# A change to a kernel

A Trainium2 kernel in raw Bass. Each change is traced through the code before it is run; then its result is given, and at the end why.

## The inputs

From the reference program:

~~~python
D_MODEL = 1024
BATCH = 1
SEQ = 512
DEPTH = 1
D_INNER = 2 * D_MODEL
D_ATTN = D_INNER // 2
D_SSM = D_INNER - D_ATTN
SB_HEAD_DIM = 64
SB_HEADS = D_ATTN // SB_HEAD_DIM
SSM_HEAD_DIM = 64
SSM_HEADS = D_SSM // SSM_HEAD_DIM
SSM_GROUPS = 2
SSM_STATE = 128
CONV_WIDTH = 4
SSD_CHUNK = 128
Q_BLOCK = 128
NORM_EPS = 1e-6
D_XBC = D_SSM + 2 * SSM_GROUPS * SSM_STATE
D_PROJ = 4 * D_ATTN + D_XBC + SSM_HEADS + D_SSM
DT_MIN = 1e-3
DT_MAX = 1e-1
DEPTH_2 = 2
N_MIXERS = 2
RWKV_HEAD = 64
RWKV_HEADS = D_MODEL // RWKV_HEAD
DECAY_LORA = 64
AAA_LORA = 64
MV_LORA = 32
GATE_LORA = 160
GN_EPS = 64e-5
N_RWKV_BRANCHES = 6
ATT_HEADS = 16
QK_HEAD = 64
V_HEAD = 64
Q_LORA = 256
KV_LORA = 128
IDX_HEADS = 8
IDX_DIM = 64
TOPK_MAX = 256
DSA_IN = Q_LORA + KV_LORA + IDX_DIM + IDX_HEADS
REL_BUCKETS = 32
REL_MAX_DIST = 128
D_FF = 2816
CONV_W = 3
DN_ALPHA = (2 * DEPTH_2) ** 0.25
DN_BETA = (8 * DEPTH_2) ** -0.25
LN_EPS = 1e-5
_drawn_inputs = setup_inputs
def setup_inputs(seed=0):
    out = dict(first_inputs(seed))
    for name, value in second_inputs(seed + 1).items():
        if name != "x":
            out[name + "_2"] = value
    return out
def setup_inputs(seed=0):
    import zlib
    import numpy as np
    out = dict(_drawn_inputs(seed))
    spreads = {}
    factors = {'conv_b': 6.389,
     'd_skip': 3.56,
     'rwkv_w1_2': 4.648,
     'rwkv_w2_2': 4.692,
     'rwkv_a0_2': 5.624,
     'rwkv_k_k_2': 8.0,
     'rwkv_k_a_2': 4.902,
     'rwkv_lnx_g_2': 8.0,
     'rwkv_lnx_b_2': 8.0,
     'dsa_q_norm_g_2': 8.0,
     'dsa_kv_norm_g_2': 8.0,
     'dsa_kidx_g_2': 8.0,
     'dsa_kidx_b_2': 8.0,
     'ffn_conv_b_2': 6.081}
    for name, (base, spread) in spreads.items():
        noise = np.random.default_rng([zlib.crc32(name.encode()), seed]).standard_normal(out[name].shape)
        drawn = base * np.exp(spread * noise) if base else spread * noise
        out[name] = jnp.asarray(drawn.astype(out[name].dtype))
    for name, factor in factors.items():
        out[name] = (out[name] * factor).astype(out[name].dtype)
    return out
~~~

## The kernel

This version passes the check below. Parts that the changes do not touch are left out, as marked.

~~~python
import numpy as np
import concourse.bass as bass
from concourse import mybir
from contextlib import ExitStack
P = 128
T = 512
D = 1024
KT = D // P
NB = T // P
HD = 64
H = D // HD
D_SSM = 1024
# ... lines 13 to 27 left out
SB_N = 1280
# ... lines 29 to 33 left out
COL_AT = {}
_n = 0
for _name, _w in COLS:
    COL_AT[_name] = _n
    _n += _w
N_COLS = _n
MATS = ["ident", "ones", "head_ones", "lt", "le", "gt", "neg_ge", "neg_ones", "flip", "neg_after", "lt_le64", "first64", "pairs64_0",
        "pairs64_1", "pairs64_2", "ident64"]
MAT_AT = {m: i for i, m in enumerate(MATS)}
# ... lines 43 to 55 left out
    return np.concatenate([np.asarray(out[m], np.float32) for m in MATS], axis=1)
# ... lines 57 to 75 left out
def program(nc, A, out, stop=None, dump=None):
# ... lines 77 to 85 left out
    def sem(name):
        section.append(nc.alloc_semaphore(name))
        return section[-1]
# ... lines 89 to 92 left out
    with ctx:
        F = [sb(f"act{i}", [P, KT, T]) for i in range(5)]
        ring = sb("weight_ring", [P, RING, CHUNK])
        cols = sb("cols", [P, N_COLS])
        squares = sb("squares", [P, len(MATS) * P])
        small = sb("small", [P, 256])
        mod = sb("mod", [P, 24])
        stat = sb("stat", [P, 2, T])
# ... lines 101 to 117 left out
        PS = ctx.enter_context(nc.psum_tensor("banks", [P, 8, T], f32))
        late = sb("late", [P, SB_N])
        aux = sb("aux", [P, 3584])
        ctx.callback(give_up, 0)
        restore("first")
        def col(name, i):
            return cols[:, COL_AT[name] + i:COL_AT[name] + i + 1]
        def mat(name):
            return squares[:, MAT_AT[name] * P:MAT_AT[name] * P + P]
        def mat4(name):
            return mat(name).unsqueeze(1).to_broadcast([P, 4, P])
        plan = []
        def planned(array, n_tiles, k_tiles, n_cols=P):
            for n in n_tiles:
# ... lines 132 to 141 stand in the diff
        planned(A["w_out"], range(16), 8)
        planned(A["w_rkv"], range(24), 8)
        planned(A["w_w1"], range(1), 8, 64)
        planned(A["w_a1"], range(1), 8, 64)
        planned(A["w_g1"], range(2), 8, 80)
        planned(A["w_o"], range(8), 8)
        planned(A["up0"], [i + j * FT for i in range(FT) for j in range(2)], 8)
        planned(A["down0"], range(FT), 8)
        planned(A["d_in"], range(4), 8)
        planned(A["d_widx"], range(1), 8, 8)
        planned(A["d_uq"], range(8), 2)
        planned(A["d_qidx"], range(4), 2)
        planned(A["d_wo"], range(8), 8)
# ... lines 155 to 157 left out
        weight_used = nc.alloc_semaphore("weight_used")
        stored = nc.alloc_semaphore("out_stored")
        at = {"issued": 0, "used": 0, "ahead": 0}
        def next_chunk(pe):
            i = at["used"]
            pe.wait_ge(weight_loaded[i % RING], 16 * (i // RING + 1))
            at["used"] += 1
            at["ahead"] = max(0, at["ahead"] - 1)
            return ring[:, i % RING, :]
# ... lines 167 to 169 left out
                def _(pe):
                    for p in programs:
                        p["tensor"](pe)
                @block.vector
                def _(dve):
                    for p in programs:
                        p["vector"](dve)
                @block.scalar
                def _(act):
                    for p in programs:
                        p["scalar"](act)
                @block.sync
                def _(sp):
                    stream(sp)
        def gemm_program(name, n_tiles, k_tiles, rhs, evac, n_cols=P, prepare=None, rhs_ready=None):
            per = -(-k_tiles // 8)
            first = at["used"] + at["ahead"]
            at["ahead"] += per * n_tiles
            names = list(evac)
            taken = {e: sem(name + "_taken_by_" + e) for e in names}
            who = lambda n: names[n % len(names)]
            nth = lambda n: n // len(names) + 1
            prepared = sem(name + "_prepared") if prepare else None
            def tensor(pe):
                for n in range(n_tiles):
                    if n >= 4:
                        pe.wait_ge(taken[who(n - 4)], nth(n - 4))
                    for k in range(k_tiles):
# ... lines 198 to 205 left out
                        if k % 8 == 7 or k == k_tiles - 1:
                            mm.then_inc(weight_used, 1)
            def run(e, eng):
                for n in range(n_tiles):
                    if who(n) == e:
                        eng.wait_ge(weight_used, first + per * (n + 1))
                        evac[e](eng, n, PS[0:n_cols, n % 4, :]).then_inc(taken[e], 1)
# ... lines 213 to 224 left out
        def split_program(name, k_tiles, rhs, evac, prepare=None, rhs_ready=None):
            x_high, x_low, w_high, w_low = open_split(name, 7, 2)
            first = at["used"] + at["ahead"]
            at["ahead"] += k_tiles
            (e, take), = evac.items()
            xh_made, xl_made, wh_made, wl_made, prepared, complete = (
                sem(f"{name}_{n}") for n in ("x_high", "x_low", "w_high", "w_low", "prepared", "complete"))
            def tensor(pe):
                for k in range(k_tiles):
# ... lines 234 to 244 left out
                    mm.then_inc(weight_used, 1)
            def take_all(eng):
                for n in range(8):
                    if n < 7:
                        eng.wait_ge(complete, n + 1)
                    else:
                        eng.wait_ge(weight_used, first + k_tiles)
                    take(eng, n, PS[:, n, :])
            def scalar(act):
                for k in range(k_tiles):
                    i = first + k
                    act.wait_ge(weight_loaded[i % RING], 16 * (i // RING + 1))
                    if k >= 2:
                        act.wait_ge(weight_used, i - 1)
                    nc.scalar.copy(w_high[:, k % 2, :], ring[:, i % RING, :]).then_inc(wh_made, 1)
# ... lines 260 to 263 left out
                    nc.scalar.copy(x_high[:, k % 2, :], rhs(k)).then_inc(xh_made, 1)
                if e == "act":
                    take_all(act)
            def vector(dve):
                if prepare:
                    prepare(0).then_inc(prepared, 1)
                for k in range(k_tiles):
# ... lines 271 to 273 left out
                    nc.vector.tensor_tensor(w_low[:, k % 2, :], ring[:, (first + k) % RING, :], w_high[:, k % 2, :].bitcast(f32), ALU.subtract).then_inc(wl_made, 1)
# ... lines 275 to 279 left out
        def split_chain(name, *jobs):
            x_high, x_low, w_high, w_low = open_split(name, 7, 2)
            first = at["used"] + at["ahead"]
# ... lines 283 to 285 left out
            xh_made, xl_made, wh_made, wl_made, prepared, complete, taken = (
                sem(f"{name}_{n}") for n in ("x_high", "x_low", "w_high", "w_low", "prepared", "complete", "taken"))
            n_prepared = [sum(1 for job, _ in steps[:s + 1] if job.get("prepare")) for s in range(len(steps))]
            def tensor(pe):
                for s, (job, k) in enumerate(steps):
# ... lines 291 to 310 left out
                    mm.then_inc(weight_used, 1)
            def take_all(eng, g):
                for n in range(8):
                    if n < 7:
                        eng.wait_ge(complete, 7 * g + n + 1)
                    else:
                        eng.wait_ge(weight_used, first + begins[g + 1])
                    jobs[g]["take"](eng, n, PS[:, n, :]).then_inc(taken, 1)
            def scalar(act):
                for s, (job, k) in enumerate(steps):
                    i = first + s
                    act.wait_ge(weight_loaded[i % RING], 16 * (i // RING + 1))
                    if s >= 2:
                        act.wait_ge(weight_used, i - 1)
                    nc.scalar.copy(w_high[:, s % 2, :], ring[:, i % RING, :]).then_inc(wh_made, 1)
# ... lines 326 to 329 left out
                    nc.scalar.copy(x_high[:, s % 2, :], job["rhs"](k)).then_inc(xh_made, 1)
# ... lines 331 to 335 left out
            def vector(dve):
# ... lines 337 to 343 left out
                for s, (job, k) in enumerate(steps):
                    prepare(s + 1)
                    dve.wait_ge(wh_made, s + 1)
                    nc.vector.tensor_tensor(w_low[:, s % 2, :], ring[:, (first + s) % RING, :], w_high[:, s % 2, :].bitcast(f32), ALU.subtract).then_inc(wl_made, 1)
# ... lines 348 to 358 left out
        def stream(sp):
            while at["issued"] < min(len(plan), at["used"] + RING):
                i = at["issued"]
                src, w = plan[i]
                if i >= RING:
                    sp.wait_ge(weight_used, i - RING + 1)
                sp.dma_start(ring[:, i % RING, 0:w], src).then_inc(weight_loaded[i % RING], 16)
                at["issued"] += 1
        def norm_program(name, x, n_tiles, n_channels, eps, gain, write, centered=False, bias=None, scratch=None, turn=0):
            summed, squared, eps_set, fixed = sem(name + "_summed"), sem(name + "_squared"), sem(name + "_eps_set"), sem(name + "_fixed")
            centred, rooted, scaled, shifted = sem(name + "_centred"), sem(name + "_rooted"), sem(name + "_scaled"), sem(name + "_shifted")
            sq = scratch
            means, squares_sum, root, eps_col = PS[:, 4 + 2 * turn, :], PS[:, 5 + 2 * turn, :], stat[:, turn, :], small[:, 250 + turn:251 + turn]
            sums = 1 if centered else 0
            def tensor(pe):
                if centered:
                    for i in range(n_tiles):
                        mm = nc.tensor.matmul(means, mat("ones"), x(i), start=i == 0, stop=i == n_tiles - 1)
                    mm.then_inc(summed, 1)
                for i in range(n_tiles):
                    pe.wait_ge(squared, i + 1)
                    mm = nc.tensor.matmul(squares_sum, mat("ones"), sq(i), start=i == 0, stop=i == n_tiles - 1)
                mm.then_inc(summed, 1)
            def scalar(act):
                for i in range(n_tiles):
                    if centered:
                        act.wait_ge(centred, i + 1)
                    nc.scalar.activation(sq(i), x(i), ACT.Square, scale=n_channels ** -0.5).then_inc(squared, 1)
                act.wait_ge(eps_set, 1)
                act.wait_ge(summed, sums + 1)
                nc.scalar.activation(root, squares_sum, ACT.Abs_reciprocal_sqrt, bias=eps_col).then_inc(rooted, 1)
                if bias is not None:
                    for i in range(n_tiles):
                        act.wait_ge(scaled, i + 1)
                        nc.scalar.activation(write(i), write(i), ACT.Identity, bias=bias(i)).then_inc(shifted, 1)
            def vector(dve):
                nc.vector.memset(eps_col, eps).then_inc(eps_set, 1)
                if centered:
                    dve.wait_ge(summed, 1)
                    for i in range(n_tiles):
                        nc.vector.scalar_tensor_tensor(out=x(i), in0=means, scalar=-1.0 / n_channels, in1=x(i),
                                                       op0=ALU.mult, op1=ALU.add).then_inc(centred, 1)
                dve.wait_ge(rooted, 1)
                fix = stat[:, 1 - turn, :]
                nc.vector.scalar_tensor_tensor(out=fix, in0=squares_sum, scalar=eps_col, in1=root, op0=ALU.add, op1=ALU.mult).then_inc(fixed, 1)
                dve.wait_ge(fixed, 1)
                nc.vector.scalar_tensor_tensor(out=fix, in0=fix, scalar=-0.5, in1=root, op0=ALU.mult, op1=ALU.mult).then_inc(fixed, 1)
                dve.wait_ge(fixed, 2)
                nc.vector.scalar_tensor_tensor(out=root, in0=fix, scalar=1.5, in1=root, op0=ALU.add, op1=ALU.mult).then_inc(fixed, 1)
                dve.wait_ge(fixed, 3)
                for i in range(n_tiles):
                    nc.vector.scalar_tensor_tensor(out=write(i), in0=x(i), scalar=gain(i), in1=root,
                                                   op0=ALU.mult, op1=ALU.mult).then_inc(scaled, 1)
            def written(pe, i):
                if bias is not None:
                    pe.wait_ge(shifted, i + 1)
                else:
                    pe.wait_ge(scaled, i + 1)
# ... lines 417 to 419 left out
        def loads(name, pairs):
            loaded = sem(name)
            with nc.Block() as block:
                @block.scalar
                def _(act):
                    for dst, src in pairs:
                        act.dma_start(dst, src).then_inc(loaded, 16)
                    act.wait_ge(loaded, 16 * len(pairs))
                @block.sync
                def _(sp):
                    stream(sp)
# ... lines 431 to 436 left out
        def checkpoint(name, ap=None):
            if stop == name:
                w = sem("dumped")
                with nc.Block() as block:
                    @block.sync
                    def _(sp):
                        sp.dma_start(dump, ap).then_inc(w, 16)
                        for i in range(RING):
                            sp.wait_ge(weight_loaded[i], 16 * len(range(i, at["issued"], RING)))
                        sp.wait_ge(w, 16)
                raise Stop
# ... lines 448 to 482 stand in the diff
                  dict(k_tiles=8, rhs=rows(h), ready=h_ready, by="act", take=lambda e, n, b: nc.scalar.mul(q[:, n, :], b, HD ** -0.5)),
                  dict(k_tiles=8, rhs=rows(h), by="act", take=copy_act(rows(k_))),
                  dict(k_tiles=8, rhs=rows(h), by="act", tokens=True, take=copy_act(lambda n: v_tok[:, n // 2, n % 2 * T:(n % 2 + 1) * T]))))
        restore("k")
        checkpoint("v", v[:, :, :])
        o = F[2]
# ... lines 489 to 491 left out
        third = lambda t, i: t[:, :, :].rearrange("p a b -> p (a b)")[:, i * SB_N:(i + 1) * SB_N]
        zs, soft, wts = [third(F[5], i) for i in range(3)], [third(F[6], i) for i in range(3)], [aux[:, 0:SB_N], aux[:, SB_N:2 * SB_N]]
        neg_ge_r, neg_ones_r, ident_r, late_r = (mats_r[:, i * P:(i + 1) * P] for i in range(4))
        zb = PS[:, 0:3, :].rearrange("p a b -> p (a b)")
        wb = PS[:, 3:6, :].rearrange("p a b -> p (a b)")
        z_ready, z_copied, size_ready, exped, logged = (sem("sb_" + n) for n in ("z_ready", "z_copied", "size", "exp_done", "log_done"))
# ... lines 498 to 503 stand in the diff
            @block.tensor
            def _(pe):
                def score(hh, dst, i):
                    nc.tensor.matmul(dst[:, SB_AT[i]:SB_AT[i] + SB_W[i]], head(k_, hh, i * P, (i + 1) * P),
                                     head(q, hh, i * P, T), start=i < 3, stop=False, skip_group_check=True)
                def hide_late(dst):
                    for i in range(NB):
                        mm = nc.tensor.matmul(dst[:, SB_AT[i]:SB_AT[i] + P], ident_r, late_r, start=False, stop=False, skip_group_check=True)
# ... lines 512 to 517 stand in the diff
                        for half in range(2):
                            mm = nc.tensor.matmul(PS[half * HD:(half + 1) * HD, 6 + p % 2, i * P:T],
                                                  v_tok[:, i, (2 * p + half) * HD:(2 * p + half + 1) * HD],
                                                  wts[half][:, SB_AT[i]:SB_AT[i] + SB_W[i]], start=i == 0, stop=i == NB - 1)
                    mm.then_inc(o_ready, 1)
                def sums(n):
                    pe.wait_ge(low_ready, n + 1)
                    for group in (range(1), range(1, NB)):
                        for part in (sp_high, sp_low):
                            for i in group:
                                for j in range(i, NB):
                                    mm = nc.tensor.matmul(wb[:, SB_AT[i] + (j - i) * P:SB_AT[i] + SB_W[i]], neg_ge_r if i == j else neg_ones_r,
                                                          part[:, n % 3, SB_AT[j]:SB_AT[j] + SB_W[j]], start=False, stop=False, skip_group_check=True)
# ... lines 531 to 538 left out
                for n in range(H):
                    if n + 3 < H:
                        pe.wait_ge(z_copied, n + 3)
                    for i in range(NB):
                        if n + 3 < H:
                            score(n + 3, zb, i)
                        if n and i < 2:
                            pe.wait_ge(w_exped, 2 * n - 1 + i)
                        score(n, wb, i)
# ... lines 548 to 553 stand in the diff
                products(H // 2 - 1)
            @block.vector
            def _(dve):
                def size(n):
                    dve.wait_ge(z_copied, n + 1)
                    if n >= 3:
                        dve.wait_ge(low_ready, n - 2)
                    nc.vector.scalar_tensor_tensor(out=soft[n % 3], in0=zs[n % 3], scalar=-1.0, in1=zs[n % 3], op0=ALU.mult, op1=ALU.min).then_inc(size_ready, 1)
                def softplus(n):
                    dve.wait_ge(logged, n + 1)
                    nc.vector.scalar_tensor_tensor(out=soft[n % 3], in0=zs[n % 3], scalar=0.0, in1=soft[n % 3], op0=ALU.max, op1=ALU.add).then_inc(soft_ready, 1)
                    dve.wait_ge(soft_ready, n + 1)
                    if n >= 3:
                        dve.wait_ge(w_ready, 2 * (n - 2))
# ... lines 568 to 573 stand in the diff
                nc.vector.tensor_copy(late_r, late[:, 0:P]).then_inc(mats_ready, 1)
                size(0)
                size(1)
                softplus(0)
                size(2)
                softplus(1)
                softplus(2)
                for n in range(H):
                    if n + 3 < H:
# ... lines 583 to 588 stand in the diff
            def _(act):
                def out_pair(p):
                    act.wait_ge(o_ready, p + 1)
                    nc.scalar.mul(o[:, p, :], PS[:, 6 + p % 2, :], EXP_UP).then_inc(o_taken, 1)
                def take_z(n):
                    act.wait_ge(z_ready, n + 1)
                    if n >= 3:
                        act.wait_ge(soft_ready, n - 2)
                    nc.scalar.copy(zs[n % 3], zb[:, 0:SB_N]).then_inc(z_copied, 1)
                def logs(n):
# ... lines 599 to 601 left out
                    nc.scalar.activation(soft[n % 3], soft[n % 3], ACT.Ln, bias=1.0, scale=EXP_UP).then_inc(logged, 1)
# ... lines 603 to 624 left out
            def _(sp):
                stream(sp)
        restore("after_sb")
        checkpoint("o", o[:, :, :])
        def conv_program(name, n_tiles, rhs, taps, w_col, b_col, dst, pair_out=None, split=None):
            first = at["used"] + at["ahead"]
            at["ahead"] += n_tiles
            step, silu_done = sem(name + "_step"), sem(name + "_silu")
            per_pair = 2 * taps + 1
            if split:
                x_high, x_low, w_high, w_low, x_src, x_ready = split
                xh_made, xl_made, wh_made, wl_made = (sem(f"{name}_{n}") for n in ("x_high", "x_low", "w_high", "w_low"))
            def high_of_weights(n):
                i = first + n
                nc.scalar.wait_ge(weight_loaded[i % RING], 16 * (i // RING + 1))
                if n >= 2:
                    nc.scalar.wait_ge(weight_used, i - 1)
                nc.scalar.copy(w_high[:, n % 2, :], ring[:, i % RING, :]).then_inc(wh_made, 1)
# ... lines 643 to 648 left out
            def tensor(pe):
                for n in range(n_tiles):
# ... lines 651 to 665 left out
                    mm.then_inc(weight_used, 1)
            def vector(dve):
# ... lines 668 to 673 left out
                for n in range(n_tiles):
                    dve.wait_ge(weight_used, first + n + 1)
                    if split and n + 2 < n_tiles:
                        low_of_weights(n + 2)
                    nc.vector.tensor_scalar(dst(n), PS[:, n % 4, :], w_col(n, taps - 1), b_col(n), ALU.mult, ALU.add).then_inc(step, 1)
                    for j in range(1, taps):
                        dve.wait_ge(step, steps(n) - taps + j)
                        nc.vector.scalar_tensor_tensor(out=dst(n)[:, j:], in0=PS[:, n % 4, 0:T - j], scalar=w_col(n, taps - 1 - j),
                                                       in1=dst(n)[:, j:], op0=ALU.mult, op1=ALU.add).then_inc(step, 1)
# ... lines 683 to 686 left out
            def scalar(act):
                if split:
                    for n in range(2):
                        high_of_weights(n)
                    for k in range(8):
                        if x_ready:
                            x_ready(act, k)
                        nc.scalar.copy(x_high[:, k, :], x_src(k)).then_inc(xh_made, 1)
                for n in range(n_tiles):
# ... lines 696 to 700 left out
                    nc.scalar.activation(dst(n), dst(n), ACT.Silu).then_inc(silu_done, 1)
# ... lines 702 to 707 left out
                def _(dve):
                    nc.vector.tensor_tensor(dst, a, b, ALU.mult)
                @block.sync
                def _(sp):
                    stream(sp)
# ... lines 713 to 728 left out
        dt_step, dt_act = sem("dt_step"), sem("dt_act")
        first = at["used"]
        with nc.Block() as block:
            @block.tensor
            def _(pe):
                w = next_chunk(pe)
                for b in range(NB):
                    for k in range(8):
                        mm = nc.tensor.matmul(PS[:, 0, b * H:(b + 1) * H], h[:, k, b * P:(b + 1) * P], w[:, k * H:(k + 1) * H], start=k == 0, stop=k == 7)
                mm.then_inc(weight_used, 1)
            @block.scalar
            def _(act):
                nc.scalar.activation(by_block(ea_), over_blocks("a_log"), ACT.Exp).then_inc(dt_act, 1)
                act.wait_ge(dt_step, 2)
                nc.scalar.activation(m_, m_, ACT.Exp).then_inc(dt_act, 1)
                act.wait_ge(dt_act, 2)
                nc.scalar.activation(m_, m_, ACT.Ln, bias=1.0).then_inc(dt_act, 1)
            @block.vector
            def _(dve):
                dve.wait_ge(weight_used, first + 1)
                nc.vector.tensor_tensor(by_block(z_), by_block(PS[:, 0, 0:64]), over_blocks("dt_bias"), ALU.add).then_inc(dt_step, 1)
                dve.wait_ge(dt_step, 1)
                nc.vector.tensor_scalar(m_, z_, 80.0, None, ALU.min).then_inc(dt_step, 1)
                dve.wait_ge(dt_act, 3)
                nc.vector.tensor_tensor(dt_, m_, z_, ALU.max).then_inc(dt_step, 1)
                dve.wait_ge(dt_step, 3)
                nc.vector.scalar_tensor_tensor(out=da_, in0=dt_, scalar=-1.0, in1=ea_, op0=ALU.mult, op1=ALU.mult).then_inc(dt_step, 1)
            @block.sync
            def _(sp):
                stream(sp)
# ... lines 759 to 766 left out
        zeroed = sem("state_zeroed")
        with nc.Block() as block:
            @block.vector
            def _(dve):
                nc.vector.memset(state, 0.0).then_inc(zeroed, 1)
# ... lines 772 to 780 left out
                    nc.tensor.matmul(PS[:, 0, 16:32], mat("ones"), da_c, start=True, stop=True).then_inc(cums, 1)
# ... lines 782 to 836 left out
                def _(act):
                    act.wait_ge(vec, 1)
                    nc.scalar.activation(etot, total, ACT.Exp).then_inc(sca, 1)
                    act.wait_ge(vec, 2)
                    nc.scalar.activation(cend, cend, ACT.Exp).then_inc(sca, 1)
                    act.wait_ge(vec, 4)
                    nc.scalar.copy(b_tok, PS[:, 3, 0:2 * P]).then_inc(sca, 1)
                    for q4 in range(4):
                        act.wait_ge(vec, 6 + 2 * q4)
                        nc.scalar.activation(c_exp[:, q4 * T:(q4 + 1) * T], PS[:, 4 + q4, :], ACT.Exp).then_inc(sca, 1)
                        act.wait_ge(vec, 7 + 2 * q4)
                        part = seg[:, q4 * T:(q4 + 1) * T]
                        nc.scalar.activation(part, part, ACT.Exp).then_inc(sca, 1)
# ... lines 850 to 867 left out
        norm_ssm, y_ssm_ready = norm_program("norm_ssm", rows(F[3]), 8, D, 1e-6, lambda i: col("ssm_norm_gain", i), rows(y_ssm),
                                             scratch=rows(F[6]))
# ... lines 870 to 883 left out
                def _(dve):
                    nc.vector.tensor_tensor(dst[:, :, 1:T], x[:, :, 0:T - 1], x[:, :, 1:T], ALU.subtract)
                    nc.vector.tensor_scalar(dst[:, :, 0:1], x[:, :, 0:1], -1.0, None, ALU.mult)
                @block.sync
                def _(sp):
                    stream(sp)
# ... lines 890 to 896 left out
                def _(pe):
                    for n in range(8):
                        if n >= 4:
                            pe.wait_ge(taken, n - 3)
                        for j, (w, hid) in enumerate(parts):
                            mm = nc.tensor.matmul(PS[:, n % 4, :], w[:, n * P:(n + 1) * P], hid, start=j == 0, stop=j == len(parts) - 1)
                        mm.then_inc(ready, 1)
# ... lines 904 to 909 left out
                    def _(act):
                        run(act)
                else:
                    @block.vector
                    def _(dve):
                        run(dve)
# ... lines 916 to 955 left out
            def _(act):
                for i in range(8):
                    act.wait_ge(e1, i + 1)
                    nc.scalar.activation(tmp[:, i, :], kk[:, i, :], ACT.Square).then_inc(e2, 1)
                act.wait_ge(e3, 1)
                nc.scalar.activation(sums16, PS[0:H, 0, :], ACT.Sqrt).then_inc(e2, 1)
# ... lines 962 to 1011 left out
            def _(act):
                act.wait_ge(s1, 13)
                nc.scalar.activation(ALL(sig), ALL(sig), ACT.Exp, scale=-C0).then_inc(s2, 1)
                act.wait_ge(s1, 15)
                nc.scalar.activation(ALL(sig), ALL(tmp), ACT.Exp, scale=C0).then_inc(s2, 1)
                act.wait_ge(s2, 2)
                nc.scalar.activation(ALL(tmp), ALL(tmp), ACT.Exp, scale=-C0).then_inc(s2, 1)
                nc.scalar.activation(e_mid, mid, ACT.Exp, scale=-C0).then_inc(s2, 1)
# ... lines 1020 to 1034 left out
            def _(dve):
                nc.vector.memset(S_, 0.0).then_inc(s_zero, 1)
# ... lines 1037 to 1047 left out
        with nc.Block() as block:
# ... lines 1049 to 1173 left out
            def _(dve):
                def take_gram(i, n, x):
# ... lines 1176 to 1184 left out
                    bank, dst = (2 * x, with_b[c % 4]) if n in (1, 3) else (2 * x, with_k[c % 4])
# ... lines 1186 to 1234 left out
            def _(pool):
                for c in range(NCH):
                    i, x = c // 2, c % 2
                    nt = with_b[c % 4].rearrange("p (h w) -> p h w", h=8)[:, :, 0:LC]
                    pool.wait_ge(gram_moved, 6 * i + 2 * x + 1)
                    nc.gpsimd.tensor_tensor(by_pair(G_[x]), by_pair(G_[x]), over_pairs(ident64), ALU.add).then_inc(start_made, 1)
                    pool.wait_ge(gram_moved, 6 * i + 2 * x + 2)
                    nc.gpsimd.tensor_tensor(by_pair(GT_[c % 4]), nt, over_pairs(first_mask_t), ALU.mult).then_inc(start_made, 1)
                    pool.wait_ge(start_made, 3 * c + 2)
                    nc.gpsimd.tensor_tensor(by_pair(GT_[c % 4]), by_pair(GT_[c % 4]), over_pairs(ident64), ALU.add).then_inc(start_made, 1)
# ... lines 1245 to 1261 left out
        yy, sq = r, tmp
# ... lines 1263 to 1266 left out
            def _(pe):
                for i in range(8):
                    mm = nc.tensor.matmul(PS[:, i, :], mat("head_ones"), yy[:, i, :], start=True, stop=True).then_inc(n3, 1)
                for i in range(8):
                    pe.wait_ge(n2, i + 1)
                    mm = nc.tensor.matmul(PS[0:H, 0, :], of_heads[:, i * H:(i + 1) * H], sq[:, i, :], start=i == 0, stop=i == 7)
                mm.then_inc(n3, 1)
                pe.wait_ge(n1, 10)
                for i in range(8):
                    nc.tensor.matmul(PS[:, i, :], to_heads[:, i * P:(i + 1) * P], sums16, start=True, stop=True).then_inc(n3, 1)
# ... lines 1277 to 1293 left out
            def _(act):
                for i in range(8):
                    act.wait_ge(n1, i + 1)
                    nc.scalar.activation(sq[:, i, :], yy[:, i, :], ACT.Square, scale=HD ** -0.5).then_inc(n2, 1)
                act.wait_ge(n1, 9)
                act.wait_ge(n3, 9)
                nc.scalar.activation(sums16, PS[0:H, 0, :], ACT.Sqrt, bias=small[0:H, 250:251]).then_inc(n2, 1)
# ... lines 1301 to 1310 left out
        def layer_norm(layer, which):
            i0 = (2 * layer + which) * 8
            return norm_program(f"ln{layer}{which}", rows(x), 8, D, 1e-5, lambda i: col("ln_g", i0 + i), rows(x), centered=True,
                 bias=lambda i: col("ln_b", i0 + i), scratch=rows(F[3]))
# ... lines 1315 to 1333 left out
        first = at["used"]
        with nc.Block() as block:
            @block.tensor
            def _(pe):
                w = next_chunk(pe)
                for b in range(NB):
                    for k in range(8):
                        mm = nc.tensor.matmul(PS[:, 0, b * 8:(b + 1) * 8], x[:, k, b * P:(b + 1) * P], w[:, k * 8:(k + 1) * 8], start=k == 0, stop=k == 7)
                mm.then_inc(weight_used, 1)
            @block.vector
            def _(dve):
                dve.wait_ge(weight_used, first + 1)
                nc.vector.tensor_scalar(w_idx, PS[:, 0, 0:32], 8 ** -0.5 * 64 ** -0.5, None, ALU.mult).then_inc(w_idx_taken, 1)
            @block.sync
            def _(sp):
                stream(sp)
        norm("norm_cq", c_q, 2, 256, 1e-6, lambda i: col("q_norm_g", i), c_q, scratch=rows(F[8]))
        norm("norm_ckv", lambda i: c_kv, 1, P, 1e-6, lambda i: col("kv_norm_g", 0), lambda i: c_kv, scratch=rows(F[8]))
        norm("norm_kidx", lambda i: k_idx, 1, P, 1e-5, lambda i: col("kidx_g", 0), lambda i: k_idx, centered=True,
             bias=lambda i: col("kidx_b", 0), scratch=rows(F[8]))
# ... lines 1354 to 1369 left out
            def _(pe):
                nc.tensor.matmul(PS[0:16, 0, :], rb, oneh[:, 0:T], start=True, stop=True)
                nc.tensor.matmul(PS[0:16, 1, 0:P], rb, oneh[:, T:BAND], start=True, stop=True).then_inc(band_made, 1)
                for b in range(NB):
                    mm = nc.tensor.transpose(PS[:, 2, b * P:(b + 1) * P], low[:, 2, b * P:(b + 1) * P], mat("ident"))
                mm.then_inc(tok_made, 1)
            @block.scalar
            def _(act):
                act.wait_ge(band_made, 1)
                nc.scalar.copy(band, PS[0:16, 0:2, :].rearrange("p a b -> p (a b)")[:, 0:BAND]).then_inc(band_taken, 1)
                act.wait_ge(tok_made, 1)
                nc.scalar.copy(ckv_tok, PS[:, 2, :]).then_inc(tok_taken, 1)
            @block.sync
            def _(sp):
                sp.wait_ge(band_taken, 1)
                sp.dma_start(band_dram.ap(), band).then_inc(band_stored, 16)
                sp.wait_ge(band_stored, 16)
                for i in range(2):
                    src = bass.AP(band_dram, i * 8 * BAND, [[1, P], [BAND, 8], [1, T]])
                    sp.dma_start(toep[i][:, :, :], src).then_inc(toep_loaded, 16)
                stream(sp)
# ... lines 1391 to 1394 left out
        with nc.Block() as block:
            @block.tensor
            def _(pe):
                for b in range(1, NB):
                    n = (b + 1) * P
                    for i in range(8):
                        half_p = slice(i % 2 * HD, (i % 2 + 1) * HD)
                        if b > 1:
                            pe.wait_ge(sc_relu, 8 * (b - 2) + i + 1)
                        nc.tensor.matmul(PS[:, i, 0:n], qi[half_p, i // 2, b * P:(b + 1) * P], low[half_p, 3, 0:n], start=True, stop=True).then_inc(sc_made, 1)
            @block.scalar
            def _(act):
                for b in range(1, NB):
                    n = (b + 1) * P
                    for i in range(8):
                        act.wait_ge(sc_made, 8 * (b - 1) + i + 1)
                        if b > 1:
                            act.wait_ge(sc_added, 9 * (b - 2) + i + 1)
                        nc.scalar.activation(rel[i][:, 0:n], PS[:, i, 0:n], ACT.Relu).then_inc(sc_relu, 1)
            @block.vector
            def _(dve):
# ... lines 1416 to 1442 left out
                nc.vector.tensor_copy(mask[:, 0, 0:P], mat("neg_after")).then_inc(select, 1)
            @block.sync
            def _(sp):
                sp.wait_ge(toep_loaded, 32)
        LG_BANK = [(2, 0), (3, 0), (2, P), (4, 0)]
# ... lines 1448 to 1455 left out
        (qa_made, qa_moved, lg_made, lg_masked, negated, exped, inverted, scaled, pt_made, pt_moved, ol_made, ol_moved,
         oo_made, oo_moved) = (sem("dsa_" + n) for n in names)
        with nc.Block() as block:
            @block.tensor
            def _(pe):
# ... lines 1461 to 1467 left out
                def logits(hh):
# ... lines 1469 to 1471 left out
                    for b in range(NB):
                        n = (b + 1) * P
                        bank, at0 = LG_BANK[b]
# ... lines 1475 to 1478 left out
                def turn(hh):
                    pe.wait_ge(scaled, 4 * hh + 4)
# ... lines 1481 to 1515 left out
            def _(dve):
                for hh in range(H):
# ... lines 1518 to 1521 left out
                    for b in range(NB):
                        n = (b + 1) * P
                        bank, at0 = LG_BANK[b]
                        nc.vector.tensor_tensor_reduce(out=lg[p][:, L_AT[b]:L_AT[b] + n], in0=PS[:, bank, at0:at0 + n], in1=mask[:, b, 0:n],
                                                       scale=1.0, scalar=-3e38, op0=ALU.add, op1=ALU.max,
# ... lines 1527 to 1532 left out
                    for b in range(NB):
                        part = lg[p][:, L_AT[b]:L_AT[b] + (b + 1) * P]
                        nc.vector.tensor_scalar(part, part, rs[:, 4 * p + b:4 * p + b + 1], None, ALU.mult).then_inc(scaled, 1)
            @block.scalar
            def _(act):
                def absorbed(hh):
# ... lines 1539 to 1541 left out
                    nc.scalar.copy(qabs[hh % 2], PS[:, 0, :]).then_inc(qa_moved, 1)
# ... lines 1543 to 1552 left out
                for hh in range(H + 1):
                    if hh + 2 < H:
                        absorbed(hh + 2)
                    if hh < H:
# ... lines 1557 to 1559 left out
                        nc.scalar.copy(pt_, PS[:, 5:8, :].rearrange("p a b -> p (a b)")[:, 0:SB_N]).then_inc(pt_moved, 1)
                    if hh:
                        act.wait_ge(oo_made, hh)
                        half_p = slice((hh - 1) % 2 * HD, ((hh - 1) % 2 + 1) * HD)
                        nc.scalar.copy(att[half_p, (hh - 1) // 2, :], PS[half_p, 0, :]).then_inc(oo_moved, 1)
                    if hh + 1 < H:
                        exps(hh + 1)
                    if hh < H:
                        act.wait_ge(ol_made, hh + 1)
                        nc.scalar.copy(olat, PS[:, 1, :]).then_inc(ol_moved, 1)
# ... lines 1570 to 1573 left out
        with nc.Block() as block:
            @block.sync
            def _(sp):
                sp.dma_start(out, ALL(x)).then_inc(stored, 16)
                sp.wait_ge(stored, 16)
def weight_tiles(w, n_cols=P):
    k, n = w.shape
    return np.ascontiguousarray(w.reshape(k // P, P, n // n_cols, n_cols).transpose(2, 1, 0, 3).reshape(n // n_cols, P, -1))
def weight_rows(w):
    return np.ascontiguousarray(w).reshape(-1, P, D)
def columns(v):
    return np.ascontiguousarray(v).reshape(-1, P).T
def lay_out(i):
    row = lambda v: np.broadcast_to(v.reshape(1, -1), (P, v.size))
    c = {"c": columns(i["c"]), "b_ada": columns(i["b_ada"]), "norm_in_gain": columns(i["norm_in_gain"]),
# ... lines 1589 to 1595 left out
         "kv_norm_g": columns(i["dsa_kv_norm_g_2"]), "kidx_g": columns(np.tile(i["dsa_kidx_g_2"][0], 2)),
         "kidx_b": columns(np.tile(i["dsa_kidx_b_2"][0], 2)),
         "ffn_conv_w": columns(i["ffn_conv_w_2"]), "ffn_conv_b": columns(i["ffn_conv_b_2"])}
    w_in = i["w_in"][0]
    d_in = i["dsa_w_in_2"][0]
    at = D_XBC0 = 4096 + 1536
# ... lines 1602 to 1608 stand in the diff
         "w_rkv": weight_rows(i["rwkv_w_rkv_2"][0]),
         "w_w1": weight_tiles(i["rwkv_w1_2"][0], 64), "w_a1": weight_tiles(i["rwkv_a1_2"][0], 64),
         "w_g1": weight_tiles(i["rwkv_g1_2"][0], 80), "w_w2": i["rwkv_w2_2"][0], "w_a2": i["rwkv_a2_2"][0],
         "w_g2": i["rwkv_g2_2"][0], "w_o": weight_rows(i["rwkv_w_o_2"][0]),
         "d_in": weight_tiles(np.concatenate([d_in[:, :384], d_in[:, 384:448], d_in[:, 384:448]], axis=1)),
         "d_widx": weight_tiles(d_in[:, 448:456], 8),
         "d_uq": weight_tiles(i["dsa_w_uq_2"][0]), "d_uk": i["dsa_w_uk_2"][0].reshape(H // 2, P, P).transpose(1, 0, 2).reshape(P, -1),
         "d_uv": i["dsa_w_uv_2"][0].transpose(1, 0, 2).reshape(P, -1), "d_qidx": weight_tiles(i["dsa_w_qidx_2"][0]),
         "d_wo": weight_rows(i["dsa_w_o_2"][0]), "rel_bias": i["rel_bias_2"]}
    a["of_heads"], a["to_heads"] = head_selectors()
    for l in range(2):
        a[f"up{l}"] = weight_tiles(i["ffn_w_up_2"][l])
# ... lines 1621 to 1633 left out
~~~

## The check

Each version is built for the chip and then run in the instruction-level simulator with its race detector on. The run must end, and the outputs must be finite and agree with the reference within bounds. A version can fail by a data race, a semaphore race, a deadlock, NaN or inf, wrong values, a read of memory that it has not written, or a refusal by the build. The simulator fills memory that was never written with NaN and refuses most reads of bytes that still belong to an earlier tile.

## Change 1, to the kernel above

~~~diff
--- before.py
+++ after.py
@@ -132,10 +132,11 @@
                 for k in range(0, k_tiles, 8):
                     w = min(8, k_tiles - k)
                     plan.append((array[n, :, k * n_cols:(k + w) * n_cols], w * n_cols))
-        planned(A["w_ada"], range(24), 8)
+        planned(A["w_ada"], range(16), 8)
         planned(A["w_q"], range(8), 8)
         planned(A["w_k"], range(8), 8)
         planned(A["w_v"], range(8), 8)
+        planned(A["w_ada"], range(16, 24), 8)
         planned(A["w_in"], range(20), 8)
         planned(A["w_dt"], range(1), 8, 16)
         planned(A["w_z"], range(8), 8)
@@ -448,35 +449,92 @@
         def rows(t):
             return lambda i: t[:, i, :]
         x, h = F[0], F[1]
-        loads("inputs_loaded", [(cols[:, :], A["cols"]), (squares[:, :], A["squares"]), (x[:, :, :], A["xT"]),
-                                (late[:, :], A["late"])])
-        c_ready, mod_taken = sem("c_ready"), sem("mod_taken")
-        first = at["used"]
-        with nc.Block() as block:
-            @block.scalar
-            def _(act):
-                nc.scalar.activation(small[:, 0:8], cols[:, COL_AT["c"]:COL_AT["c"] + 8], ACT.Silu).then_inc(c_ready, 1)
-            @block.tensor
-            def _(pe):
-                pe.wait_ge(c_ready, 1)
-                for n in range(24):
-                    w = next_chunk(pe)
-                    for k in range(8):
-                        mm = nc.tensor.matmul(PS[:, 0, n:n + 1], w[:, k * P:(k + 1) * P], small[:, k:k + 1], start=k == 0, stop=k == 7)
-                    mm.then_inc(weight_used, 1)
-            @block.vector
-            def _(dve):
-                dve.wait_ge(weight_used, first + 24)
-                nc.vector.tensor_tensor(mod[:, :], PS[:, 0, 0:24], cols[:, COL_AT["b_ada"]:COL_AT["b_ada"] + 24], ALU.add).then_inc(mod_taken, 1)
-                dve.wait_ge(mod_taken, 1)
-                nc.vector.scalar_tensor_tensor(out=small[:, 8:16], in0=mod[:, 8:16], scalar=1.0,
-                                               in1=cols[:, COL_AT["norm_in_gain"]:COL_AT["norm_in_gain"] + 8],
-                                               op0=ALU.add, op1=ALU.mult).then_inc(mod_taken, 1)
-            @block.sync
-            def _(sp):
-                stream(sp)
-        norm_in, h_ready = norm_program("norm_in", rows(x), 8, D, 1e-6, lambda i: small[:, 8 + i:9 + i], rows(h),
-                                        bias=lambda i: mod[:, i:i + 1], scratch=rows(F[3]))
+        n_early = (MAT_AT["ones"] + 1) * P
+        c_ready, zeroed, mod_taken = sem("c_ready"), sem("rows_zeroed"), sem("mod_taken")
+        rows_made, rows_taken, cols_made = sem("ada_rows_made"), sem("ada_rows_taken"), sem("ada_cols_made")
+        cols_in, mats_in, x_in, rest_in = sem("cols_in"), sem("mats_in"), sem("x_in"), sem("rest_in")
+        squared, summed, rooted, fixed, eps_set = (sem("norm_in_" + n) for n in ("squared", "summed", "rooted", "fixed", "eps_set"))
+        scaled, shifted = sem("norm_in_scaled"), sem("norm_in_shifted")
+        root, fix, eps_col, sq = stat[:, 0, :], stat[:, 1, :], small[:, 250:251], F[3]
+        def ada_rows(pe, bank):
+            for k in range(8):
+                w, g = next_chunk(pe), k % 4 * 32
+                for half in range(2):
+                    mm = nc.tensor.matmul(PS[g:g + 1, bank + half, :], small[:, k:k + 1], w[:, half * T:(half + 1) * T],
+                                          start=k < 4, stop=k >= 4, skip_group_check=True)
+                mm.then_inc(weight_used, 1)
+            return mm
+        def ada_cols(row_of, bank, at_col):
+            for n in range(8):
+                mm = nc.tensor.matmul(PS[:, bank, at_col + n:at_col + n + 1], row_of(n), mat("ones")[:, 0:1], start=True, stop=True, skip_group_check=True)
+            return mm
+        def first_tensor(pe):
+            pe.wait_ge(c_ready, 1)
+            pe.wait_ge(zeroed, 4)
+            ada_rows(pe, 0)
+            pe.wait_ge(mats_in, 16)
+            for i in range(KT):
+                pe.wait_ge(squared, i + 1)
+                mm = nc.tensor.matmul(PS[:, 5, :], mat("ones"), sq[:, i, :], start=i == 0, stop=i == KT - 1)
+            mm.then_inc(summed, 1)
+            pe.wait_ge(rows_taken, 2)
+            ada_cols(lambda n: aux[:, n * P:(n + 1) * P], 4, 0).then_inc(cols_made, 1)
+            ada_rows(pe, 2)
+            pe.wait_ge(rows_taken, 4)
+            ada_cols(lambda n: aux[:, D + n * P:D + (n + 1) * P], 6, 0).then_inc(cols_made, 1)
+        def first_scalar(act):
+            act.dma_start(cols[:, :], A["cols"]).then_inc(cols_in, 16)
+            act.dma_start(squares[:, 0:n_early], A["squares"][:, 0:n_early]).then_inc(mats_in, 16)
+            for i in range(0, KT, 2):
+                act.dma_start(x[:, i:i + 2, :], A["xT"][:, i:i + 2, :]).then_inc(x_in, 16)
+            act.dma_start(squares[:, n_early:], A["squares"][:, n_early:]).then_inc(rest_in, 16)
+            act.dma_start(late[:, :], A["late"]).then_inc(rest_in, 16)
+            act.wait_ge(cols_in, 16)
+            nc.scalar.activation(small[:, 0:8], cols[:, COL_AT["c"]:COL_AT["c"] + 8], ACT.Silu).then_inc(c_ready, 1)
+            for i in range(KT):
+                act.wait_ge(x_in, 16 * (i // 2 + 1))
+                nc.scalar.activation(sq[:, i, :], x[:, i, :], ACT.Square, scale=D ** -0.5).then_inc(squared, 1)
+            act.wait_ge(weight_used, 8)
+            for half in range(2):
+                nc.scalar.copy(aux[:, half * T:(half + 1) * T], PS[:, half, :]).then_inc(rows_taken, 1)
+            act.wait_ge(eps_set, 1)
+            act.wait_ge(summed, 1)
+            nc.scalar.activation(root, PS[:, 5, :], ACT.Abs_reciprocal_sqrt, bias=eps_col).then_inc(rooted, 1)
+            act.wait_ge(weight_used, 16)
+            for half in range(2):
+                nc.scalar.copy(aux[:, D + half * T:D + (half + 1) * T], PS[:, 2 + half, :]).then_inc(rows_taken, 1)
+            act.wait_ge(mod_taken, 3)
+            for i in range(KT):
+                act.wait_ge(scaled, i + 1)
+                nc.scalar.activation(h[:, i, :], h[:, i, :], ACT.Identity, bias=mod[:, i:i + 1]).then_inc(shifted, 1)
+            act.wait_ge(rest_in, 32)
+        def first_vector(dve):
+            for bank in range(4):
+                nc.vector.memset(PS[:, bank, :], 0.0).then_inc(zeroed, 1)
+            nc.vector.memset(eps_col, 1e-6).then_inc(eps_set, 1)
+            b_ada = cols[:, COL_AT["b_ada"]:COL_AT["b_ada"] + 24]
+            dve.wait_ge(cols_in, 16)
+            dve.wait_ge(cols_made, 1)
+            nc.vector.tensor_tensor(mod[:, 8:16], PS[:, 4, 0:8], b_ada[:, 8:16], ALU.add).then_inc(mod_taken, 1)
+            dve.wait_ge(mod_taken, 1)
+            nc.vector.scalar_tensor_tensor(out=small[:, 8:16], in0=mod[:, 8:16], scalar=1.0,
+                                           in1=cols[:, COL_AT["norm_in_gain"]:COL_AT["norm_in_gain"] + 8],
+                                           op0=ALU.add, op1=ALU.mult).then_inc(mod_taken, 1)
+            dve.wait_ge(rooted, 1)
+            nc.vector.scalar_tensor_tensor(out=fix, in0=PS[:, 5, :], scalar=eps_col, in1=root, op0=ALU.add, op1=ALU.mult).then_inc(fixed, 1)
+            dve.wait_ge(fixed, 1)
+            nc.vector.scalar_tensor_tensor(out=fix, in0=fix, scalar=-0.5, in1=root, op0=ALU.mult, op1=ALU.mult).then_inc(fixed, 1)
+            dve.wait_ge(fixed, 2)
+            nc.vector.scalar_tensor_tensor(out=root, in0=fix, scalar=1.5, in1=root, op0=ALU.add, op1=ALU.mult).then_inc(fixed, 1)
+            dve.wait_ge(fixed, 3)
+            dve.wait_ge(mod_taken, 2)
+            for i in range(KT):
+                nc.vector.scalar_tensor_tensor(out=h[:, i, :], in0=x[:, i, :], scalar=small[:, 8 + i:9 + i], in1=root,
+                                               op0=ALU.mult, op1=ALU.mult).then_inc(scaled, 1)
+            dve.wait_ge(cols_made, 2)
+            nc.vector.tensor_tensor(mod[:, 0:8], PS[:, 6, 0:8], b_ada[:, 0:8], ALU.add).then_inc(mod_taken, 1)
+        norm_in = {"tensor": first_tensor, "vector": first_vector, "scalar": first_scalar}
+        h_ready = lambda eng, i: eng.wait_ge(shifted, i + 1)
         q, k_, v = F[2], F[3], F[4]
         v_tok = v[:, :, :].rearrange("p a b -> p (a b)").rearrange("p (b c) -> p b c", b=NB)
         run_stage(norm_in, split_chain("qkv",
@@ -498,6 +556,8 @@
         soft_ready, high_ready, low_ready = sem("sb_soft_ready"), sem("sb_high_ready"), sem("sb_low_ready")
         w_ready, w_exped, wts_ready = sem("w_ready"), sem("w_exped"), sem("wts_ready")
         o_ready, o_taken, mats_ready = sem("o_ready"), sem("o_taken"), sem("sb_mats_ready")
+        gate_zeroed, gate_taken, gate_cols, gate_done = sem("gate_zeroed"), sem("gate_rows_taken"), sem("gate_cols_made"), sem("gate_done")
+        gate_first = at["used"]
         with nc.Block() as block:
             def head(t, hh, a, b):
                 return t[hh % 2 * HD:(hh % 2 + 1) * HD, hh // 2, a:b]
@@ -512,6 +572,8 @@
                     return mm
                 def products(p):
                     pe.wait_ge(wts_ready, 2 * p + 2)
+                    if p == 0:
+                        pe.wait_ge(gate_done, 1)
                     if p >= 2:
                         pe.wait_ge(o_taken, p - 1)
                     for i in range(NB):
@@ -548,6 +610,12 @@
                     if n + 3 < H:
                         hide_late(zb).then_inc(z_ready, 1)
                     hide_late(wb)
+                    if n == 0:
+                        pe.wait_ge(gate_zeroed, 2)
+                        ada_rows(pe, 6)
+                    if n == 1:
+                        pe.wait_ge(gate_taken, 2)
+                        ada_cols(lambda i: stat[:, i // 4, i % 4 * P:(i % 4 + 1) * P], 6, 0).then_inc(gate_cols, 1)
                     if n >= 2 and n % 2 == 0:
                         products(n // 2 - 1)
                     sums(n)
@@ -568,6 +636,8 @@
                     nc.vector.tensor_copy(sp_high[:, n % 3, :], soft[n % 3]).then_inc(high_ready, 1)
                     dve.wait_ge(high_ready, n + 1)
                     nc.vector.tensor_tensor(sp_low[:, n % 3, :], soft[n % 3], sp_high[:, n % 3, :].bitcast(f32), ALU.subtract).then_inc(low_ready, 1)
+                for half in range(2):
+                    nc.vector.memset(PS[:, 6 + half, :], 0.0).then_inc(gate_zeroed, 1)
                 nc.vector.tensor_copy(neg_ge_r, mat("neg_ge")).then_inc(mats_ready, 1)
                 nc.vector.tensor_copy(neg_ones_r, mat("neg_ones")).then_inc(mats_ready, 1)
                 nc.vector.tensor_copy(ident_r, mat("ident")).then_inc(mats_ready, 1)
@@ -583,6 +653,13 @@
                         size(n + 3)
                     dve.wait_ge(w_exped, 2 * n + 2)
                     nc.vector.tensor_scalar(wts[n % 2], wts[n % 2], 1.0, None, ALU.min).then_inc(wts_ready, 1)
+                    if n == 0:
+                        dve.wait_ge(weight_used, gate_first + 8)
+                        for half in range(2):
+                            nc.vector.tensor_copy(stat[:, half, :], PS[:, 6 + half, :]).then_inc(gate_taken, 1)
+                    if n == 1:
+                        dve.wait_ge(gate_cols, 1)
+                        nc.vector.tensor_tensor(mod[:, 16:24], PS[:, 6, 0:8], cols[:, COL_AT["b_ada"] + 16:COL_AT["b_ada"] + 24], ALU.add).then_inc(gate_done, 1)
                     if n + 3 < H:
                         softplus(n + 3)
             @block.scalar
@@ -1602,7 +1679,7 @@
     a = {"xT": np.ascontiguousarray(i["x"][0].T.reshape(KT, P, T).transpose(1, 0, 2)),
          "cols": np.ascontiguousarray(np.concatenate([c[n] for n, _ in COLS], axis=1)),
          "squares": square_constants(), "late": late_constant(), "bucket1h": bucket_constant(),
-         "w_ada": weight_tiles(i["w_ada"][0]),
+         "w_ada": np.concatenate([weight_rows(i["w_ada"][0][:, n * D:(n + 1) * D]) for n in (1, 0, 2)]),
          "w_q": weight_rows(w_in[:, :D]), "w_k": weight_rows(w_in[:, D:2 * D]),
          "w_v": weight_rows(w_in[:, 2 * D:3 * D]), "w_in": weight_tiles(w_in[:, 3 * D:at]), "w_z": weight_rows(w_in[:, at + 16:]),
          "w_dt": weight_tiles(w_in[:, at:at + 16], 16), "w_out": weight_rows(i["w_out"][0]),
~~~

### Trace

1. Hunks, in order.
 - Plan: `w_ada` is split into tiles 0-15 first, then q, k, v (24 chunks), then tiles 16-23.
 - First stage: `loads` and the ada block go. `first_tensor`, `first_scalar` and `first_vector` replace `norm_program`, touching banks 0-6, `aux`, `stat`, `small`, `mod`, `F[3]`, the ring and new semaphores.
 - Stick-breaking block: new gate semaphores, and `gate_first = at["used"]`.
 - PE: `products(0)` waits `gate_done`; `ada_rows(pe, 6)` is added at n=0 and `ada_cols` at n=1.
 - DVE: memsets of banks 6 and 7, copies into `stat`, and the write of `mod[:, 16:24]`.
 - Host: `w_ada` becomes three `weight_rows` blocks in the order 1, 0, 2.

2. Layout. `weight_rows` gives `[8, P, D]` per block, so chunk k holds rows k*128 to k*128+127 and 1024 columns, the same chunk width as before. Block order 1, 0, 2 means scale first (mod 8:16), shift next (mod 0:8), gate last (16:24). `first_vector` writes 8:16 from the first result and 0:8 from the second. Tiles 16-23 feed the gate. This agrees.

3. Arithmetic of `ada_rows`. Does the partial-sum scheme accumulate properly? k=0..3 write partitions 0, 32, 64, 96 with `start=True`; k=4..7 add to the same rows. The Trainium skill (PSUM) states that `first_mm` clears bits per bank and 32-partition quadrant, so k=1 does not disturb k=0. It also says that data on inactive partitions is left alone, so the memset zeros remain in the other 124 rows. `ada_cols` multiplies the transpose of [128 rows, 128 columns] by a column of ones, which sums the four live rows. The values are right, and the start partitions are legal column tiles.

4. Loads and readers in the first stage. `small[:, 0:8]` is guarded by `c_ready`, and `cols` on DVE by `cols_in`. `ones` lies in the early part of `squares`, guarded by `mats_in`. x is loaded in pairs: i=0 waits 16, i=7 waits 64. Four x DMAs share one semaphore. Can intermediate counts be met by a later DMA's engines? `act.wait_ge(x_in, 16)` can be met by a mixture of increments from the four DMAs in flight, because completion is not FIFO. The skill (DMA) warns of exactly this: one semaphore per in-flight slot. So the first `Square` on `x[:, 0, :]` is not strictly protected: a wait for 16, 32 or 48 may pass on another pair's partial increments. That is a possible semaphore race. `rest_in` is waited only at its total of 32, so it is sound; `cols_in` and `mats_in` have one DMA each.

5. How firm is that? All four are issued back to back by `act.dma_start(...).then_inc(x_in, 16)` with no wait between them, and ACT waits at 16. Different increments can meet the wait: on the chip the fault is possible. Whether the simulator models increments per engine or per DMA, the Trainium skill does not say. This stays open for the ranking.

6. Ring index of the next stage. `split_chain` does `first = at["used"] + at["ahead"]` when it is called. The call is an argument of `run_stage(norm_in, split_chain("qkv", ...`, so it runs before any engine program is traced. Formerly the ada block had already traced 24 `next_chunk` calls, so `first` was 24. Now the 16 `next_chunk` calls sit inside `first_tensor`, which runs only when `run_stage` traces it. Does anything reserve the 16? `gemm_program` and `split_program` print `at["ahead"] += ...`; the new code has no such line for `norm_in`. No chunk is consumed earlier in the printed lines. So `first` is 0, although the q weights are chunks 16 to 23.

7. Following that. In `split_chain` scalar, s=0 gives i=0: `act.wait_ge(weight_loaded[0], 16)`, then a copy out of `ring[:, 0, :]`. The wait was satisfied long ago by chunk 0, which is an ada chunk. When ACT arrives it has passed `weight_used >= 16`. By then `stream` may issue every chunk up to 16+RING-1, since chunk i waits only for `weight_used >= i - RING + 1`. RING is left out, but whatever its value, slot 0 belongs to a chunk m*RING in the range 16 to 16+RING-1. That chunk's DMA is issued after a count of at most 16, and ACT's read has no wait on its completion. So the copy and the DMA write of slot 0 are unordered. The same holds for s=1 with slot 1. DVE's `w_low` subtraction reads `ring[:, (first + s) % RING, :]` ordered only behind `wh_made`, and inherits the fault.

8. Later trips. At s=8, i=8 and `weight_used >= 7` is already met, so `w_high` slots are not held back on the right count: the copy at s=2 waits for 1 where reuse needs the matmuls of step 0, which count 17. ACT may overwrite `w_high[:, 0, :]` while PE reads it. `take_all(g=0)` waits at n=7 for `weight_used >= 0 + 8` instead of 24, so bank 7 is not held by that wait. Even without a race, if RING does not divide 16 the slot would be another chunk's. All counts are too low, so no wait becomes unreachable through this, and deadlock is not indicated.

9. First-stage PSUM. Banks 0-1 are copied by ACT after `weight_used >= 8`, while PE works on 5; it goes on to 4, then 2-3, only after `rows_taken` 2. Bank 4 is read by DVE after `cols_made` 1, and bank 6 after 2. The split chain's first matmuls need x_high from `shifted`, which follows `mod_taken` 3, and DVE's reads of banks 4, 5 and 6 all precede that. The `aux` rows are guarded by `rows_taken` 2 and 4. DVE reads `eps_col` behind `rooted`, which follows `eps_set`. These close.

10. Gate. Its block is traced after the previous stage, so `gate_first` is 16+24 = 40, the plan index of tile 16. PE at n=0 waits `gate_zeroed` 2; DVE does those memsets before anything else. DVE n=0 waits `w_exped` 2, which needs `sums(0)`, placed after `ada_rows` on PE. PE n=1 waits `gate_taken` 2, set by DVE in trip 0. `products(0)` at n=2 waits `gate_done`, set in DVE trip 1, which needs only `sums(1)`. No cycle is found, and banks 6 and 7 are free before the products.

11. Weighing. The missing reservation of 16 chunks makes split-chain reads of the ring, on every build, unordered with the weight DMAs, with under-counted reuse waits behind them. The shared `x_in` is reached earlier and is a semaphore hazard if the check treats increments of concurrent DMAs as interchangeable. The ring error is certain from the index arithmetic, and would give wrong products even if no race were reported. The forecast is a failure by a data race on the weight ring, with a semaphore race as the nearest alternative and wrong values behind that.

Verdict before the run: it fails with a data race (chance of passing: 4 in 100).

### Result

The version failed with a semaphore race.

~~~text
SemaphoreRace: Activation (I-940) waits for semaphore $116 x_in >= 16, which can be met by Activation (I-931) (incremented it to 16) and also by Activation (I-934) (incremented it to 64): on hardware the wait may pass after either.
~~~

## Trying a fix

Step 4 found this: I-940 is ACT's wait for `x_in >= 16`, I-931 and I-934 two of the four x DMAs. Each pair needs its own semaphore, which keeps the staged loading. Step 6's unreserved 16 chunks are mended too with `at["ahead"] += 16`, making `first` 16.

~~~diff
--- before.py
+++ after.py
@@ -453,5 +453,6 @@
         c_ready, zeroed, mod_taken = sem("c_ready"), sem("rows_zeroed"), sem("mod_taken")
         rows_made, rows_taken, cols_made = sem("ada_rows_made"), sem("ada_rows_taken"), sem("ada_cols_made")
-        cols_in, mats_in, x_in, rest_in = sem("cols_in"), sem("mats_in"), sem("x_in"), sem("rest_in")
+        cols_in, mats_in, rest_in = sem("cols_in"), sem("mats_in"), sem("rest_in")
+        x_in = [sem(f"x_in_{i}") for i in range(KT // 2)]
         squared, summed, rooted, fixed, eps_set = (sem("norm_in_" + n) for n in ("squared", "summed", "rooted", "fixed", "eps_set"))
         scaled, shifted = sem("norm_in_scaled"), sem("norm_in_shifted")
@@ -487,5 +488,5 @@
             act.dma_start(squares[:, 0:n_early], A["squares"][:, 0:n_early]).then_inc(mats_in, 16)
             for i in range(0, KT, 2):
-                act.dma_start(x[:, i:i + 2, :], A["xT"][:, i:i + 2, :]).then_inc(x_in, 16)
+                act.dma_start(x[:, i:i + 2, :], A["xT"][:, i:i + 2, :]).then_inc(x_in[i // 2], 16)
             act.dma_start(squares[:, n_early:], A["squares"][:, n_early:]).then_inc(rest_in, 16)
             act.dma_start(late[:, :], A["late"]).then_inc(rest_in, 16)
@@ -493,5 +494,5 @@
             nc.scalar.activation(small[:, 0:8], cols[:, COL_AT["c"]:COL_AT["c"] + 8], ACT.Silu).then_inc(c_ready, 1)
             for i in range(KT):
-                act.wait_ge(x_in, 16 * (i // 2 + 1))
+                act.wait_ge(x_in[i // 2], 16)
                 nc.scalar.activation(sq[:, i, :], x[:, i, :], ACT.Square, scale=D ** -0.5).then_inc(squared, 1)
             act.wait_ge(weight_used, 8)
@@ -536,4 +537,5 @@
         norm_in = {"tensor": first_tensor, "vector": first_vector, "scalar": first_scalar}
         h_ready = lambda eng, i: eng.wait_ge(shifted, i + 1)
+        at["ahead"] += 16
         q, k_, v = F[2], F[3], F[4]
         v_tok = v[:, :, :].rearrange("p a b -> p (a b)").rearrange("p (b c) -> p b c", b=NB)
~~~

Each x semaphore now has one DMA and one total, 16, so no other increment can meet its wait. The reservation makes the q, k and v steps read chunks 16 to 39, and `next_chunk` counts the 40 down to zero, leaving `gate_first` at 40. Three more semaphores are taken. What remains is a use of `aux` or `stat` in left-out lines, which could hide a second fault; a pass is likely. Chance of passing: 85 in 100.

The patched version passed the check.

The pass confirms that the four `x_in` semaphores and the reservation together satisfy the check; the patched version was not run on a chip. The first hunks cure the reported race and keep the staged x loads. No run tested `at["ahead"] += 16` alone. The forecast's "counts the 40 down to zero" rests on left-out lines that would reserve the 24 chunks of `split_chain`. `gate_first` does not depend on either reservation: it is `at["used"]`, which counts the `next_chunk` calls, 16 printed ones and the 24 of `split_chain`, whose lines are left out. One wait for 64 before the first `Square` would also order the reads, giving up the overlap with later pairs.

## Why change 1 failed

The deciding rule is the Trainium skill's DMA page: completion is not FIFO per issuing engine, so when DMAs in flight share a semaphore, a wait for less than their total does not say which of them has landed. Where the counted increments are those of DMAs, an increment that a wait did not count is safe only if it is ordered after the wait or after the counted increments, and the x loads had neither order. By that page the fault is real on a chip too. In the earlier kernel `loads` waited once for `16 * len(pairs)`, the total.

The trace in hindsight. Steps 4 and 5 reached the reported fault, but step 11 ranked it second and forecast a data race on the weight ring. Step 11 itself says that `x_in` "is reached earlier", then sets it below the ring because the checker might not treat concurrent increments as interchangeable. The check lists a semaphore race among its failures, and the waits for 16, 32 and 48 can each be met by different increments. ACT meets these waits before any read of the ring in `split_chain`, so a semaphore race was the likelier report.

The second fault, steps 6 to 8, also stands by the printed index arithmetic: no printed line reserved the 16 ada chunks before `split_chain` took `first`. The patched version adds `at["ahead"] += 16`, so it does not have that fault; what the ring error alone would have reported was not run.

Step 11 goes too far in saying that the ring error "would give wrong products even if no race were reported": by step 8 the slots belong to other chunks only if RING does not divide 16, and RING is not printed.

To carry over. When several DMAs in flight share one semaphore, check whether any wait is for less than their total. Such a wait is sound only if the increments that it does not count are ordered after it or after the ones that it counts; otherwise give each DMA its own semaphore or wait for the total.
